# A change to a kernel

A Trainium2 kernel in raw Bass. Each change is traced through the code before it is run; then its result is given, and at the end why.

## The inputs

From the reference program:

~~~python
D_MODEL = 1024
BATCH = 1
SEQ = 256
DEPTH = 1
CHUNK = 64
D_SSM = D_MODEL // 2
SSM_GROUP = 16
N_GROUPS = D_SSM // SSM_GROUP
STATE = 64
N_HEADS = 8
HEAD_DIM = 64
D_ATTN = N_HEADS * HEAD_DIM
D_IN = D_SSM + 3 * D_ATTN
D_FF = 4 * D_MODEL
Q_BLOCK = 128
EPS = 1e-6
DT_MIN = 1e-3
DT_MAX = 1e-1
DEPTH_2 = 2
CONF_WIDTH = 512
CONF_KERNEL = 31
SC_WIDTH = 512
SC_KERNEL = 3
MLA_HEADS = 8
QK_NOPE = 64
QK_ROPE = 32
V_HEAD = 64
Q_LORA = 384
KV_LORA = 256
MLA_WIDTH = MLA_HEADS * V_HEAD
ROPE_THETA = 10000.0
N_BRANCH = 3
LN_EPS = 1e-5
RMS_EPS = 1e-6
DEEPNORM_ALPHA = (2 * DEPTH_2) ** 0.25
DEEPNORM_BETA = (8 * DEPTH_2) ** -0.25
ADA_SCALE = 0.5
IN_SIZES = (2 * CONF_WIDTH, CONF_WIDTH, 3 * SC_WIDTH, SC_WIDTH, Q_LORA, KV_LORA, QK_ROPE, MLA_WIDTH, N_BRANCH * D_MODEL)
D_IN_2 = 2 * CONF_WIDTH + CONF_WIDTH + 3 * SC_WIDTH + SC_WIDTH + Q_LORA + KV_LORA + QK_ROPE + MLA_WIDTH + N_BRANCH * D_MODEL
_drawn_inputs = setup_inputs
def setup_inputs(seed=0):
    out = dict(first_inputs(seed))
    for name, value in second_inputs(seed + 1).items():
        if name != "x":
            out[name + "_2"] = value
    return out
def setup_inputs(seed=0):
    import zlib
    import numpy as np
    out = dict(_drawn_inputs(seed))
    spreads = {}
    factors = {'norm_mix': 5.242,
     'A_re': 200.0,
     'A_im': 3.214,
     'log_dt': 3.423,
     'B_re': 4.565,
     'B_im': 4.572,
     'C_re': 4.59,
     'C_im': 4.588,
     'b_glu': 8.0,
     'b_gate': 8.0,
     'norm_mlp': 3.313,
     'norm_final': 2.754,
     'b_ada_2': 8.0,
     'conv_a_w_2': 3.494,
     'conv_a_b_2': 8.0,
     'ln_a_g_2': 8.0,
     'ln_a_b_2': 8.0,
     'w_a_out_2': 3.21,
     'q_norm_g_2': 8.0,
     'kv_norm_g_2': 8.0,
     'w_uq_2': 8.0,
     'w_ukv_2': 4.176,
     'w_c_out_2': 4.274}
    for name, (base, spread) in spreads.items():
        noise = np.random.default_rng([zlib.crc32(name.encode()), seed]).standard_normal(out[name].shape)
        drawn = base * np.exp(spread * noise) if base else spread * noise
        out[name] = __import__('jax').numpy.asarray(drawn.astype(out[name].dtype))
    for name, factor in factors.items():
        out[name] = (out[name] * factor).astype(out[name].dtype)
    return out
~~~

## The kernel

This version passes the check below. Parts that the changes do not touch are left out, as marked.

~~~python
import math
from contextlib import ExitStack
import numpy as np
import concourse.bass as bass
from concourse import mybir
F32 = mybir.dt.float32
F32R = mybir.dt.float32r
I32 = mybir.dt.int32
ALU = mybir.AluOpType
ACT = mybir.ActivationFunctionType
AX = mybir.AxisListType
P = 128
T = 256
D = 1024
KT = D // P
# ... lines 16 to 63 left out
def schedule():
# ... lines 65 to 77 left out
    def wide(job, layer, name, col, width, row=0):
        for n in range(width // 256):
            panel(job, layer, n, name, row, col + 256 * n, KT, 256, 1)
# ... lines 81 to 83 left out
    def step(kind, a=0, b=0):
        order.append((kind, a, b))
    def ada_panel(i):
        panel("ada", i // 12, i % 12, "w_ada_2", 0, 256 * (i % 12), KT, 256, 1, split=False)
# ... lines 88 to 125 left out
    for m in range(HEADS + 1):
# ... lines 127 to 152 left out
        panel("gate", 0, m, "w_gate", 0, 256 * m, KT, 256, 1)
# ... lines 154 to 187 left out
    for n in range(4):
        panel("out", 0, n, "w_out", 0, 256 * n, KT, 256, 1)
# ... lines 190 to 193 left out
    for c in range(chunks + 1):
        if c < chunks:
            for n in range(2):
                panel("ff1", 0, 2 * c + n, "w_ff1", 0, W * c + 256 * n, KT, 256, 1)
# ... lines 198 to 208 left out
    for l in range(LAYERS):
        panel("q_lat", l, 0, "w_in_2", 0, CQ, KT, 256, 1)
# ... lines 211 to 216 left out
        panel("q_lat", l, 1, "w_in_2", 0, CQ + 256, KT, 128, 1)
        panel("kv_lat", l, 0, "w_in_2", 0, CKV, KT, 256, 1)
        panel("k_rope", l, 0, "w_in_2", 0, CKR + ROPE - QK, KT, QK, 1)
# ... lines 220 to 237 left out
        between = [(job, at, n) for job, at in (("xb", XB), ("gc", GC), ("gb", GB), ("bg", BG), ("ag", AG)) for n in range(2)]
        for h in range(HEADS + 2):
# ... lines 240 to 243 left out
            job, at, n = between[h]
            panel(job, l, n, "w_in_2", 0, at + 256 * n, KT, 256, 1)
# ... lines 246 to 260 left out
        for n in range(4):
            panel("merge1", l, n, "w_in_2", 0, CM + D + 256 * n, KT, 256, 1)
# ... lines 263 to 267 left out
        for n in range(4):
            panel("merge2", l, n, "w_in_2", 0, CM + 2 * D + 256 * n, KT, 256, 1)
# ... lines 270 to 278 left out
        for n in range(4):
            panel("w_o", l, n, "w_o_2", 0, 256 * n, KT, 256, 1)
# ... lines 281 to 320 left out
def build(nc, t, out, marks, dry):
    ctx = ExitStack()
    with ctx:
        sems = {}
        counts = {}
        def sem(name):
            if name not in sems:
                sems[name] = ctx.enter_context(nc.semaphore(name))
                counts[name] = 0
            return sems[name]
# ... lines 331 to 335 left out
        def over(name, *key):
            sem(name)
            return 1 if dry and (name, *key) not in marks else marks[(name, *key)]
# ... lines 339 to 343 left out
        def landed(q):
            return sem(f"raw{q['index'] % RAW}"), 16 * (q["index"] // RAW + 1)
        def slot_free(q):
            return sem(f"raw_free{q['index'] % RAW}"), q["index"] // RAW + 1
        class Count:
            def __init__(self, own):
                self.own = own
                self.last = (sem(own), 0)
            def event(self, name, *key):
                s, _ = event(name, *key)
                self.last = (s, counts[name])
                return s, 1
            def step(self):
                return self.event(self.own)
            def bank_free(self, g):
                self.last = (sem(f"bank_free{g % 2}"), g // 2 + 1)
                return self.last[0], 1
        def sb(name, shape, dt=F32):
            return ctx.enter_context(nc.sbuf_tensor(name, shape, dt))
        def bank(name):
            return ctx.enter_context(nc.psum_tensor(name, [P, 512], F32))
        raw = sb("raw", [P, RAW, SLOT])
        w_hi = sb("w_hi", [P, HL, SLOT], F32R)
        w_lo = sb("w_lo", [P, HL, SLOT], F32R)
        u_hi = sb("u_hi", [P, KT, T], F32R)
        u_lo = sb("u_lo", [P, KT, T], F32R)
        v_hi = [sb("va_hi", [P, WT, T], F32R), sb("vb_hi", [P, WT, T], F32R)]
        v_lo = [sb("va_lo", [P, WT, T], F32R), sb("vb_lo", [P, WT, T], F32R)]
        h = sb("h", [P, KT, T])
        par = sb("par", [P, NPAR])
        ident = sb("ident", [P, P])
        ones = sb("ones", [P, P])
        ntri = sb("ntri", [P, P])
        nones = sb("nones", [P, P])
        mask1 = sb("mask1", [P, 384])
        neg1 = sb("neg1", [P, 384])
        mask2 = sb("mask2", [P, 384])
        rot = sb("rot", [P, ROPE])
        pos = sb("pos", [P, T], I32)
        rows5 = sb("rows5", [P, 5 * T])
        nmean, rcos, rsin = (rows5[:, T * i:T * i + T] for i in range(3))
# ... lines 385 to 390 stand in the diff
        rest_g = sb("rest_g", [P, KT])
        rest_b = sb("rest_b", [P, KT])
        sums = sb("sums", [P, 2, 2])
        nmax = sb("nmax", [P, 2, 2])
        mx = sb("mx", [P, 2, 2])
        rsum = sb("rsum", [P, 2, 2])
        AREA = 18110
        area = sb("area", [P, AREA])
        spot = [0]
        def cut(*shape):
            n = math.prod(shape)
            a = area[:, spot[0]:spot[0] + n]
            spot[0] += n
            assert spot[0] <= AREA, spot
            if len(shape) == 2:
                return a.rearrange("p (a b) -> p a b", a=shape[0])
            if len(shape) == 3:
                return a.rearrange("p (a b c) -> p a b c", a=shape[0], b=shape[1])
            return a
        def pair(ap):
            return ap.rearrange("p (a n) -> p a n", a=2)
        tmp = cut(KT, T)
        gates = cut(16, T)
        ussm = cut(WT, T)
        q1 = cut(WT, T)
        k1 = cut(WT, T)
        v1 = cut(2, W)
        merged = cut(KT, T)
        ct = cut(2, 4, P)
        bt = cut(2, 4, P)
        bst = merged[:, 0:2, :]
        bd = merged[:, 2:6, :].rearrange("p (a b) n -> p a (b n)", a=2)
        btmp = merged[:, 6:7, :].rearrange("p a n -> p (a n)")
        state6 = cut(2 * T)
        small = state6[:, 0:22 * 16].rearrange("p (a n) -> p a n", a=22)
        power = cut(8, 3, 16)
        xs = cut(4, 2, T)
        states = [xs[:, i] for i in range(4)] + [merged[:, 4:6, :], merged[:, 6:8, :], pair(state6), pair(rows5[:, 0:2 * T])]
        stick_w = cut(2, 384)
        stick_z = tmp[:, 4:7, :].rearrange("p a n -> p (a n)").rearrange("p (a n) -> p a n", a=2)
        stick = [stick_z[:, 0], stick_z[:, 1], stick_w[:, 0], stick_w[:, 1]]
# ... lines 432 to 435 left out
        spot[0] = KT * T
# ... lines 437 to 457 left out
        pg = [bank("pg0"), bank("pg1")]
# ... lines 459 to 462 left out
        def spread(ap, *shape):
            return ap.unsqueeze(1).broadcast_to(list(shape))
# ... lines 465 to 499 left out
        def sums_before(key):
            key = SUMS[SUMS.index(key) - 1]
            name = "ada" if key[0] == "ada" else "nmean" if key[0] in ("mean_a", "mean") else "root"
            return sem(name), over(name, 0) if key[0] == "ada" else over(name, ("lat_kv", key[1]) if key[0] == "lat" else key)
        def next_splits(at, ahead):
            passed = sum(q["split"] for q in PANELS[:at])
            within = RAW if PANELS[at]["split"] else 2
            while ahead[0] < min(passed + HL, len(SPLIT)) and SPLIT[ahead[0]]["index"] < at + within:
                yield SPLIT[ahead[0]]
                ahead[0] += 1
        def first_splits(n, ahead):
            while ahead[0] < n:
                yield SPLIT[ahead[0]]
                ahead[0] += 1
        block = ctx.enter_context(nc.Block())
        @block.sync
        def _(sp):
            for j in range(4):
                sp.dma_start(h[:, 2 * j:2 * j + 2, :], t["x_t"].rearrange("(k p) n -> p k n", p=P)[:, 2 * j:2 * j + 2, :]
                             ).then_inc(sem(f"x_landed{j}"), 16)
            for q in PANELS:
                n = q["index"] % RAW
                if q["index"] >= RAW:
                    sp.wait_ge(sem(f"raw_free{n}"), q["index"] // RAW)
                w = t[q["name"]][q["layer"], q["row"]:q["row"] + P * q["kt"], q["col"]:q["col"] + q["cols"]]
                sp.dma_start(slot(raw, q), w.rearrange("(k p) n -> p k n", p=P)).then_inc(sem(f"raw{n}"), 16)
            for j in range(4):
                sp.wait_ge(sem("affine"), over("affine", LAYERS - 1, 2 * j + 1))
                sp.dma_start(out.rearrange("(k p) n -> p k n", p=P)[:, 2 * j:2 * j + 2, :],
                             h[:, 2 * j:2 * j + 2, :]).then_inc(sem("stored"), 16)
            sp.wait_ge(sem("stored"), 4 * 16)
        @block.gpsimd
        def _(pool):
            c = Count("const")
            pool.dma_start(par[:, :], t["params"]).then_inc(sem("par_landed"), 16)
            pool.dma_start(bst, t["b_state"]).then_inc(sem("s5_landed"), 16)
            pool.dma_start(ct, t["c_state"]).then_inc(sem("s5_landed"), 16)
            pool.dma_start(pos[NOPE:QK, :], t["positions"].partition_broadcast(ROPE)).then_inc(sem("pos_landed"), 16)
            pool.memset(ones[:, :], 1.0).then_inc(*c.event("const", "ones"))
            pool.memset(nones[:, :], -1.0).then_inc(*c.step())
            pool.memset(ident[:, :], 0.0).then_inc(*c.step())
            pool.memset(mask1[:, :], 1.0).then_inc(*c.step())
            pool.memset(neg1[:, :], 0.0).then_inc(*c.step())
# ... lines 543 to 549 stand in the diff
                                      base=0, pattern=[[-1, P]], channel_multiplier=1).then_inc(*c.step())
            for lo, w in ((0, 256), (256, 128)):
                pool.affine_select(out=mask1[:, lo:lo + w], in_=mask1[:, lo:lo + w], compare_op=ALU.is_gt,
                                          fill=0.0, base=0, pattern=[[1, w]], channel_multiplier=-1).then_inc(*c.step())
                pool.affine_select(out=neg1[:, lo:lo + w], in_=neg1[:, lo:lo + w], compare_op=ALU.is_gt,
                                          fill=-BIG, base=0, pattern=[[1, w]], channel_multiplier=-1).then_inc(*c.step())
            for lo in (0, 256):
                pool.affine_select(out=mask2[:, lo:lo + P], in_=mask2[:, lo:lo + P], compare_op=ALU.is_ge,
                                          fill=-BIG, base=0, pattern=[[-1, P]], channel_multiplier=1).then_inc(*c.step())
            half_rope = ROPE // 2
            for sign, base in ((-1.0, -half_rope), (1.0, half_rope)):
                pool.wait_ge(*c.last)
                pool.affine_select(out=rot[NOPE:QK, :], in_=rot[NOPE:QK, :], compare_op=ALU.not_equal,
                                          fill=sign, base=base, pattern=[[-1, ROPE]], channel_multiplier=1).then_inc(*c.step())
            pool.wait_ge(*c.last)
            pool.memset(sums[:, :, :], 0.0).then_inc(*c.event("const", "all"))
            ahead = [0]
            def low_halves(some):
                for q in some:
                    pool.wait_ge(sem("w_hi"), over("w_hi", q["s"]))
                    if q["s"] >= HL:
                        past = SPLIT[q["s"] - HL]
                        pool.wait_ge(sem("groups"), past["g"] + past["groups"] - 1 + 1)
                    n = q["kt"] * q["cols"]
                    r, s = q["index"] % RAW, q["s"] % HL
                    pool.tensor_tensor(w_lo[:, s, 0:n], raw[:, r, 0:n], w_hi[:, s, 0:n].bitcast(F32),
                                       ALU.subtract).then_inc(sem(f"raw_free{r}"), 1)
            for kind, a, b in ORDER:
                if kind == "panel":
                    low_halves(next_splits(a, ahead))
                elif kind == "split_ahead":
                    low_halves(first_splits(a, ahead))
        @block.scalar
        def _(act):
            c = Count("act")
            ahead = [0]
            def fn(out_, in_, func, **kw):
                act.wait_ge(*c.last)
                return act.activation(out_, in_, func, **kw)
            def split_ahead(n, _):
                high_halves(first_splits(n, ahead))
            def silu(_, __):
                act.wait_ge(sem("par_landed"), 16)
                act.wait_ge(sem("const"), over("const", "all"))
                fn(silu_c[:, :], col("c", 0, KT), ACT.Sigmoid).then_inc(*c.event("c_sig"))
# ... lines 595 to 603 left out
            def take(g, dst, src, func=ACT.Copy, **kw):
                act.wait_ge(sem("groups"), g + 1)
                act.wait_ge(*c.last)
                act.activation(dst, src, func, **kw).then_inc(*c.bank_free(g))
            def square_root(key, region, mean_of, eps, which=0):
                act.wait_ge(sem("stats"), over("stats", ("lat", key[1]) if key[0] in ("lat_q", "lat_kv") else key))
                if key[0] != "norm" or key[1]:
                    act.wait_ge(sem("rstd"), over("rstd", ROOTS[ROOTS.index(key) - 1]))
                fn(root[:, which, :], p_s[:, region * T:region * T + T], ACT.Sqrt, bias=eps,
                   scale=1.0 / mean_of).then_inc(*c.event("root", key))
            def split(key, _):
                o = OPERANDS[key]
                if o["after"] is not None:
                    act.wait_ge(sem("groups"), o["after"] + 1)
                if isinstance(key, tuple) and key[0] == "u":
                    l = key[1]
                    act.wait_ge(sem("scale1"), over("scale1", l))
                    for j in range(KT):
                        if l == 0:
                            act.wait_ge(sem("h_rows"), over("h_rows", j))
                        else:
                            act.wait_ge(sem("ln_rows"), over("ln_rows", l - 1, j // 2))
                        fn(u_hi[:, j, :], h[:, j, :], ACT.Identity, bias=shift1[:, j:j + 1],
                           scale=scale1[:, j:j + 1]).then_inc(*(c.event("hi", key, j // 2) if j % 2 else c.step()))
                    return
                for j, (a, b) in enumerate(o["pieces"]):
                    if o["ready"] == "rows":
                        act.wait_ge(sem("rows"), over("rows", key, j))
                    elif o["ready"]:
                        act.wait_ge(sem("gt_used"), over("gt_used", find(o["ready"], key[1], j if len(o["pieces"]) > 1 else 1)["gt"]))
                    fn(o["hi"][:, a:b, :], o["src"][:, a:b, :], ACT.Copy).then_inc(*c.event("hi", key, j))
            def norm_squares(k, j):
                if k == 0:
                    act.wait_ge(sem(f"x_landed{j}"), 16)
                else:
                    for s, v in emptied([groups_of("out" if k == 1 else "ff2")[j - 4]]):
                        act.wait_ge(s, v)
                fn(tmp[:, 2 * j:2 * j + 2, :], h[:, 2 * j:2 * j + 2, :], ACT.Square).then_inc(*c.event("squares", ("norm", k), j))
            def norm(k, _):
                square_root(("norm", k), 0, D, RMS_EPS)
            def ada_take(i, _):
# ... lines 645 to 651 stand in the diff
                high_halves(next_splits(p, ahead))
                both = pair(pg[g % 2][:, :])
                if job == "ssm":
                    take(g, ussm[:, 2 * n:2 * n + 2, :], both)
                elif job == "q":
                    take(g, q1[:, 2 * n:2 * n + 2, :], both, scale=DH ** -0.5)
                elif job == "k":
                    take(g, k1[:, 2 * n:2 * n + 2, :], both)
                elif job == "v":
                    take(g, v1[:, :, 256 * n:256 * n + 256], both)
                elif job == "gate":
                    act.wait_ge(sem("groups"), g + 1)
                    fn(gates[:, 2 * n, :], both[:, 0, :], ACT.Sigmoid, bias=col("b_gate", 2 * n)).then_inc(*c.step())
                    take(g, gates[:, 2 * n + 1, :], both[:, 1, :], ACT.Sigmoid, bias=col("b_gate", 2 * n + 1))
                elif job == "glu":
                    for i in range(2):
                        b = pair(pg[(g + i) % 2][:, :])
                        act.wait_ge(sem("groups"), g + i + 1)
                        act.wait_ge(sem("lo"), over("lo", "y", 0))
                        fn(yt[:, 2 * i, :], b[:, 0, :], ACT.Sigmoid, bias=col("b_glu", 2 * i)).then_inc(*c.step())
                        take(g + i, yt[:, 2 * i + 1, :], b[:, 1, :], ACT.Sigmoid, bias=col("b_glu", 2 * i + 1))
                elif job == "ff1":
                    f, f2 = 4 * (n % 2), 4 * (n % 2) + 2
                    for s, v in emptied([g]):
                        act.wait_ge(s, v)
                    if n >= 2:
                        act.wait_ge(sem("ff_lo"), over("ff_lo", n - 2))
                    fn(tmp[:, f2:f2 + 2, :], tmp[:, f:f + 2, :], ACT.Square).then_inc(*c.step())
                    ch = n // 2
                    past = groups_of("ff2")[4 * (ch - 2) + 3] if ch >= 2 else groups_of("glu" if ch == 0 else "up_ssm")[-1]
                    act.wait_ge(sem("groups"), past + 1)
                    fn(v_hi[(ch + 1) % 2][:, 2 * (n % 2):2 * (n % 2) + 2, :], tmp[:, f2:f2 + 2, :], ACT.Copy).then_inc(*c.event("ff_hi", n))
                elif job == "q_lat":
                    take(g, q_lat[:, 2 * n:2 * n + q["cols"] // P, :], both[:, 0:q["cols"] // P, :])
                elif job == "kv_lat":
                    take(g, kv_lat, both)
                elif job == "k_rope":
                    take(g, kpe[NOPE:QK, :], pg[g % 2][NOPE:QK, 0:T])
                elif job == "a2":
                    take(g, acc[:, 2 * n:2 * n + 2, :], both, ACT.Sigmoid)
                elif job == "uq":
                    for i in range(2):
                        a = 4 * n + 2 * i
                        take(g + i, qf[0:QK, a:a + 2, :], pair(pg[(g + i) % 2][0:QK, :]))
                elif job == "ukv":
                    for i in range(4):
                        take(g + i, kf[0:NOPE, 2 * i:2 * i + 2, :], pair(pg[(g + i) % 2][0:NOPE, :]))
                    for i in range(2):
                        take(g + 4 + i, v2[:, i, :], pg[(g + 4 + i) % 2][:, :])
                elif job == "xb":
                    take(g, xbv[:, 2 * n:2 * n + 2, :], both)
                elif job in ("cg", "ag", "bg"):
                    gt_free(q["gt"])
                    act.wait_ge(sem("groups"), g + 1)
                    fn(gtmp[:, q["gt"] % 2, :], pg[g % 2][:, :], ACT.Sigmoid).then_inc(*c.event("sigmoid", q["gt"]))
                elif job in ("branch0", "branch1", "branch2"):
                    before = {"branch1": None, "branch2": "merge1", "branch0": "merge2"}[job]
                    for i in range(2):
# ... lines 710 to 712 left out
                        take(g + i, ybr[:, a:a + 2, :], pair(pg[(g + i) % 2][:, :]))
                elif job in ("merge0", "merge1", "merge2"):
                    gt_free(q["gt"])
                    take(g, gtmp[:, q["gt"] % 2, :], pg[g % 2][:, :], ACT.Sigmoid)
# ... lines 717 to 793 left out
            def ln_affine(l, _):
                for j in range(KT):
                    if l < LAYERS - 1:
                        act.wait_ge(sem("rows"), over("rows", ("u", l + 1), j // 2))
                        fn(h[:, j, :], h[:, j, :], ACT.Identity, bias=rest_b[:, j:j + 1],
                           scale=rest_g[:, j:j + 1]).then_inc(*(c.event("alpha_h", l + 1) if j == KT - 1 else c.step()))
# ... lines 800 to 813 left out
        def _(dve):
# ... lines 815 to 827 left out
            def take(g, out_, a, b, op):
                dve.wait_ge(sem("groups"), g + 1)
                dve.wait_ge(*c.last)
                dve.tensor_tensor(out_, a, b, op).then_inc(*c.bank_free(g))
# ... lines 832 to 841 left out
            def invert(key, which=0):
                dve.wait_ge(sem("root"), over("root", key))
                dve.wait_ge(*c.last)
                dve.reciprocal(rstd[:, which, :], root[:, which, :]).then_inc(*c.event("rstd", key))
            def norm(k, _):
# ... lines 847 to 852 left out
                for j in range(KT):
                    dve.wait_ge(*before)
                    dst = tmp[:, j, :] if k < 2 else h[:, j, :]
                    ins = dve.scalar_tensor_tensor(out=dst, in0=h[:, j, :], scalar=col(name, j), in1=rstd[:, 0, :],
                                                   op0=ALU.mult, op1=ALU.mult)
                    ins.then_inc(*(c.event("h_rows", j) if k == 2 else c.event("rows", key, j // 2) if j % 2 else c.step()))
# ... lines 859 to 887 left out
            def s5_prep(_, __):
# ... lines 889 to 924 left out
                fre = S(15).unsqueeze(2).broadcast_to(wide)
                fim = S(16).unsqueeze(2).broadcast_to(wide)
# ... lines 927 to 929 left out
                for comp, (x, y, op) in enumerate(((bre, bim, ALU.subtract), (bim, bre, ALU.add))):
                    tt(bt3, fre, x, ALU.mult).then_inc(*c.step())
                    tt(bt4, fim, y, ALU.mult).then_inc(*c.step())
                    for g2 in range(2):
                        rows = slice(64 * g2, 64 * g2 + 64)
# ... lines 935 to 959 left out
                    pair_done[r] = c.last
            pair_done = {}
            def scan_up(f, _):
                for r in range(FOUR * f, FOUR * f + FOUR):
                    pair_done[r] = (sem("bu_sb"), over("bu_sb", r))
                for k in range(LEVELS):
                    d = 1 << k
                    sweep_step(f, k, slice(2 * d - 1, T, 2 * d), slice(d - 1, T, 2 * d), False)
            def scan_down(f, _):
                for k in range(LEVELS - 2, -1, -1):
                    d = 1 << k
                    sweep_step(f, k, slice(3 * d - 1, T, 2 * d), slice(2 * d - 1, T - d, 2 * d), k == 0)
            def s5_y(f, _):
                dve.wait_ge(sem("cx"), over("cx", LAST_PAIR[f]))
                stt(yv[:, f, :], ussm[:, f, :], col("D_skip", f),
                    p_y[:, T * (f % 2):T * (f % 2) + T], ALU.mult, ALU.add).then_inc(*c.event("y_rows", f))
            def s5_inner(f, _):
                dve.wait_ge(sem("y_sq"), over("y_sq", f))
                ts(y1, y1, 0.044715, 1.0, ALU.mult, ALU.add).then_inc(*c.step())
                tt(y1, y1, yv[:, f, :], ALU.mult).then_inc(*c.event("y_inner", f))
            def s5_gelu(f, _):
                dve.wait_ge(sem("y_sig"), over("y_sig", f))
                tt(yv[:, f, :], yv[:, f, :], y1, ALU.mult).then_inc(*(c.event("rows", "y", 0) if f == WT - 1 else c.step()))
            def stick_soft(hd, _):
                dve.wait_ge(sem("log1p"), over("log1p", hd))
                stt(stick[1], p_z[:, 0:384], 0.0, stick[0], ALU.max, ALU.add).then_inc(*c.step())
                tt(stick[1], stick[1], mask1[:, :], ALU.mult).then_inc(*c.event("soft", hd))
            def stick_weights(hd, _):
                dve.wait_ge(sem("fails"), over("fails", hd))
                if hd >= 2:
                    dve.wait_ge(sem("o_stick"), over("o_stick", hd - 2))
                stt(stick[2 + hd % 2], p_c[:, 0:384], 0.0, neg1[:, :], ALU.min, ALU.add).then_inc(*c.event("logw", hd))
            def ada_end(part, _):
                first, end = ADA_PARTS[part]
                dve.wait_ge(sem("ada_turned"), over("ada_turned", end - 1))
                for l in range(LAYERS):
                    a, b = max(2 * first, 24 * l), min(2 * end, 24 * l + 24)
                    if a < b:
                        ps = p_s if part == 0 else p_c
                        tt(ada[:, l, a - 24 * l:b - 24 * l], ps[:, a:b], col(("b_ada", l), a - 24 * l, b - a),
                           ALU.add).then_inc(*(c.event("ada", part) if b == 2 * end else c.step()))
            def silu(_, __):
                dve.wait_ge(sem("c_sig"), over("c_sig"))
                tt(silu_c[:, :], silu_c[:, :], col("c", 0, KT), ALU.mult).then_inc(*c.event("silu_c"))
            def glu_mul(_, __):
                for s, v in emptied(groups_of("glu")):
                    dve.wait_ge(s, v)
                tt(yv, yv, yt, ALU.mult).then_inc(*c.event("rows", "yg", 0))
            def panel(p, _):
                q = PANELS[p]
                job, l, n, g = q["job"], q["layer"], q["n"], q["g"]
                both = pair(pg[g % 2][:, :])
                gt = pair(gtmp[:, q["gt"] % 2, :]) if q["gt"] is not None else None
                if job in ("up_attn", "up_ssm"):
                    for i in range(2):
                        a = 4 * n + 2 * i
                        b = pair(pg[(g + i) % 2][:, :])
                        if job == "up_attn":
                            take(g + i, merged[:, a:a + 2, :], b, gates[:, KT + a:KT + a + 2, :], ALU.mult)
                        else:
                            take(g + i, tmp[:, 0:2, :], b, gates[:, a:a + 2, :], ALU.mult)
                            tt(merged[:, a:a + 2, :], merged[:, a:a + 2, :], tmp[:, 0:2, :],
                               ALU.add).then_inc(*c.event("rows", "u1", a // 2))
                elif job == "out":
                    take(g, h[:, 2 * n:2 * n + 2, :], both, h[:, 2 * n:2 * n + 2, :], ALU.add)
                elif job == "ff2":
                    for i in range(2):
                        a = 4 * (n % 2) + 2 * i
                        take(g + i, h[:, a:a + 2, :], pair(pg[(g + i) % 2][:, :]), h[:, a:a + 2, :], ALU.add)
                elif job == "ff1":
                    f, ch = 4 * (n % 2), n // 2
                    dve.wait_ge(sem("groups"), g + 1)
                    dve.wait_ge(*c.last)
                    dve.tensor_scalar(tmp[:, f:f + 2, :], both, 0.0, None, ALU.max).then_inc(*c.bank_free(g))
                    dve.wait_ge(sem("ff_hi"), over("ff_hi", n))
                    half = slice(2 * (n % 2), 2 * (n % 2) + 2)
                    tt(v_lo[(ch + 1) % 2][:, half, :], tmp[:, f + 2:f + 4, :],
                       v_hi[(ch + 1) % 2][:, half, :].bitcast(F32), ALU.subtract).then_inc(*c.event("ff_lo", n))
                elif job == "a1":
                    for s, v in emptied(groups_of("a2", l)):
                        dve.wait_ge(s, v)
                    take(g, apad[:, 2 * n:2 * n + 2, CONV_A - 1:], both, acc[:, 2 * n:2 * n + 2, :], ALU.mult)
                elif job == "gc":
                    for s, v in emptied(groups_of("xb", l)):
                        dve.wait_ge(s, v)
                    take(g, bpad[:, 2 * n:2 * n + 2, CONV_B - 1:], both, xbv[:, 2 * n:2 * n + 2, :], ALU.mult)
                elif job == "gb":
                    take(g, bconv[:, 2 * n:2 * n + 2, :], both, bconv[:, 2 * n:2 * n + 2, :], ALU.mult)
                elif job in ("cg", "ag", "bg"):
                    dve.wait_ge(sem("sigmoid"), over("sigmoid", q["gt"]))
                    dst = {"cg": cgate, "ag": agate}[job][:, 2 * n:2 * n + 2, :] if job != "bg" else gt
                    take(g, dst, both, gt, ALU.mult)
                    if job == "bg":
                        tt(bconv[:, 2 * n:2 * n + 2, :], bconv[:, 2 * n:2 * n + 2, :], gt, ALU.mult).then_inc(*c.event("gt_used", q["gt"]))
                elif job in ("merge0", "merge1", "merge2"):
                    for s, v in emptied([g, find("branch%s" % job[-1], l, n // 2)["g"] + n % 2]):
                        dve.wait_ge(s, v)
                    a = slice(2 * n, 2 * n + 2)
# ... lines 1058 to 1071 left out
            def rope_tables(_, __):
# ... lines 1073 to 1075 left out
                rows = slice(NOPE, QK)
# ... lines 1077 to 1084 left out
            def modulate(l, _):
# ... lines 1086 to 1089 left out
                for j in range(KT):
# ... lines 1091 to 1096 left out
            def modulate_columns(l, _):
                gain, bias = col(("ln_g", l - 1), 0, KT), col(("ln_b", l - 1), 0, KT)
# ... lines 1099 to 1111 left out
            def rope(l, _):
                rows = slice(NOPE, QK)
# ... lines 1114 to 1120 left out
                for i in range(4):
                    b = (p_bu, p_z, p_c, p_o)[i]
                    a = slice(2 * i, 2 * i + 2)
# ... lines 1124 to 1127 left out
            def conv_a(l, part):
# ... lines 1129 to 1131 left out
                for k in range(first, min(first + CONV_STEP, CONV_A)):
                    for j in tiles:
                        w = col(("conv_a_w", l), 4 * k + j)
                        dve.wait_ge(*done[j])
                        if k == 0:
                            ins = dve.tensor_scalar(acc[:, j, :], apad[:, j, 0:T], w, col(("conv_a_b", l), j), ALU.mult, ALU.add)
                        else:
                            ins = dve.scalar_tensor_tensor(out=acc[:, j, :], in0=apad[:, j, k:k + T], scalar=w,
                                                           in1=acc[:, j, :], op0=ALU.mult, op1=ALU.add)
                        ins.then_inc(*(c.event("conv_a", l, j) if k == CONV_A - 1 else c.step()))
# ... lines 1142 to 1148 left out
            def scores(l, hd):
# ... lines 1150 to 1154 left out
                for i, (lo, hi) in enumerate(((0, P), (P, 3 * P))):
                    dve.wait_ge(*c.last)
                    dve.tensor_reduce(mx[:, b, i:i + 1], soft[:, b, lo:hi], AX.X, ALU.max).then_inc(*c.step())
# ... lines 1158 to 1201 left out
            dve.wait_ge(sem("const"), over("const", "all"))
# ... lines 1203 to 1205 left out
                         ada_end=ada_end, glu_mul=glu_mul, rope_tables=rope_tables, modulate=modulate, modulate_columns=modulate_columns,
                         latent_norm=latent_norm, rope=rope, conv_a=conv_a, conv_b=conv_b, scores=scores,
                         normalise=normalise, context=context, ln_a_mean=ln_a_mean, ln_a_var=ln_a_var,
                         ln_a_out=ln_a_out, ln_centre=ln_centre, ln=ln)
            for kind, a, b in ORDER:
                if kind in steps:
                    steps[kind](a, b)
        @block.tensor
        def _(pe):
            def sum_tiles(key, src, tiles, region):
                if SUMS.index(key):
                    pe.wait_ge(*sums_before(key))
                for j in range(tiles):
                    ins = pe.matmul(p_s[:, region * T:region * T + T], ones[:, :], src[:, j, :], start=j == 0,
                                    stop=j == tiles - 1)
                return ins
            def three(dst, w_h, w_l, x_h, x_l, first, last_):
                pe.matmul(dst, w_h, x_h, start=first, stop=False)
                pe.matmul(dst, w_h, x_l, start=False, stop=False)
                return pe.matmul(dst, w_l, x_h, start=False, stop=last_)
            def group_start(g):
                if g >= 2:
                    for s, v in emptied([g - 2]):
                        pe.wait_ge(s, v)
            begun = set()
            def blocks(q, g, widths, x_hi, x_lo, waits):
                wh, wl = slot(w_hi, q), slot(w_lo, q)
                group_start(g)
                for i, (a, m) in enumerate(widths):
                    for k in range(q["kt"]):
                        if i == 0 and k in waits:
                            pe.wait_ge(*waits[k])
                        ins = three(pg[g % 2][0:m, i * T:i * T + T], wh[:, k, a:a + m], wl[:, k, a:a + m],
                                    x_hi[:, k, :], x_lo[:, k, :], k == 0, k == q["kt"] - 1)
                ins.then_inc(sem("groups"), 1)
            def panel(p, _):
                q = PANELS[p]
                job, l, n, g = q["job"], q["layer"], q["n"], q["g"]
                if job == "ada":
                    pe.wait_ge(*landed(q))
                    pe.wait_ge(sem("silu_c"), over("silu_c"))
# ... lines 1247 to 1253 stand in the diff
                waits = {}
                if job == "ff2":
                    ch = n // 2
                    pe.wait_ge(sem("ff_lo"), over("ff_lo", 2 * ch + 1))
                    xh, xl = v_hi[(ch + 1) % 2], v_lo[(ch + 1) % 2]
                else:
                    key = operand_of(q)
                    o = OPERANDS[key]
                    waits = {a: (sem("lo"), over("lo", key, j)) for j, (a, b) in enumerate(o["pieces"])} if key not in begun else {}
                    begun.add(key)
                    xh, xl = o["hi"], o["lo"]
                if job == "v":
                    wh, wl = slot(w_hi, q), slot(w_lo, q)
                    group_start(g)
                    for tt in range(2):
                        for k in range(KT):
                            tok = slice(P * tt, P * tt + P)
                            dst = pg[g % 2][:, T * tt:T * tt + T]
                            pe.matmul(dst, xh[:, k, tok], wh[:, k, :], start=k == 0, stop=False)
                            pe.matmul(dst, xh[:, k, tok], wl[:, k, :], start=False, stop=False)
                            ins = pe.matmul(dst, xl[:, k, tok], wh[:, k, :], start=False, stop=k == KT - 1)
                    ins.then_inc(sem("groups"), 1)
                elif job == "uq":
                    for i in range(2):
                        blocks(q, g + i, [(QK * (2 * i + j), QK) for j in range(2)], xh, xl, waits if i == 0 else {})
                elif job == "ukv":
                    for i in range(4):
                        blocks(q, g + i, [(P * (2 * i + j), P) for j in range(2)], xh, xl, waits if i == 0 else {})
                    wh, wl = (slot(x, q).rearrange("p k (h m) -> p k h m", h=HEADS)[:, :, :, NOPE:P] for x in (w_hi, w_lo))
                    for tt in range(2):
                        group_start(g + 4 + tt)
                        dst = pg[(g + tt) % 2][:, :].rearrange("p (h m) -> p h m", h=HEADS)
                        tok = slice(P * tt, P * tt + P)
                        for k in range(q["kt"]):
                            pe.matmul(dst, xh[:, k, tok], wh[:, k], start=k == 0, stop=False)
                            pe.matmul(dst, xh[:, k, tok], wl[:, k], start=False, stop=False)
                            ins = pe.matmul(dst, xl[:, k, tok], wh[:, k], start=False, stop=k == q["kt"] - 1)
                        ins.then_inc(sem("groups"), 1)
                else:
                    for i in range(q["groups"]):
                        left = min(256, q["cols"] - 256 * i)
                        blocks(q, g + i, [(256 * i + P * j, min(P, left - P * j)) for j in range((left + P - 1) // P)],
                               xh, xl, waits if i == 0 else {})
            def sum_piece(key, src, j, region):
                if j == 0 and SUMS.index(key):
                    pe.wait_ge(*sums_before(key))
                for i in (2 * j, 2 * j + 1):
                    ins = pe.matmul(p_s[:, region * T:region * T + T], ones[:, :], src[:, i, :], start=i == 0, stop=i == KT - 1)
                if j == 3:
                    ins.then_inc(*event("stats", key))
            def norm_sums(k, j):
                pe.wait_ge(sem("squares"), over("squares", ("norm", k), j))
                sum_piece(("norm", k), tmp, j, 0)
            def ada_turn(i, _):
                q = find("ada", i // 12, i % 12)
                part = next(k for k, (a, b) in enumerate(ADA_PARTS) if i < b)
                ps = p_s if part == 0 else p_c
                if i == 0:
                    pe.wait_ge(*sums_before(("ada", 0)))
                elif i == ADA_PARTS[1][0]:
                    pe.wait_ge(sem("logw"), over("logw", HEADS - 1))
                elif part > 1 and i == ADA_PARTS[part][0]:
# ... lines 1316 to 1326 stand in the diff
                pe.wait_ge(sem("b_diag"), over("b_diag", 1, 1))
                for comp, b in enumerate((p_bu, p_z)):
                    for f in range(4):
                        ins = pe.transpose(b[:, P * f:P * f + P], bd[:, comp, P * f:P * f + P], ident[:, :])
                ins.then_inc(*event("bt_ps"))
            def bu(r, _):
                pe.wait_ge(sem("bt"), over("bt", 1))
                for s, v in emptied(groups_of("ssm")):
                    pe.wait_ge(s, v)
                if r != BU_ORDER[0]:
                    pe.wait_ge(sem("bu_sb"), over("bu_sb", BU_ORDER[BU_ORDER.index(r) - 1]))
                f, rows = r // 4, slice(32 * (r % 4), 32 * (r % 4) + 32)
                for comp in range(2):
                    ins = pe.matmul(p_bu[:, T * comp:T * comp + T], bt[rows, comp, f, :], ussm[rows, f, :],
                                    start=True, stop=True)
                ins.then_inc(*event("bu", r))
            def s5_out(r, _):
                pe.wait_ge(sem("scan"), over("scan", r))
                pe.wait_ge(sem("ct"), over("ct"))
                f, rows = r // 4, slice(32 * (r % 4), 32 * (r % 4) + 32)
                if f:
                    pe.wait_ge(sem("y_rows"), over("y_rows", f - 1))
                x = states[r % len(states)]
                for comp in range(2):
                    ins = pe.matmul(p_y[rows, T * (f % 2):T * (f % 2) + T], ct[:, comp, f, rows], x[:, comp, :],
                                    start=comp == 0, stop=comp == 1)
                ins.then_inc(*event("cx", r))
            def qk(dst, hd, stop):
                rows, f = slice(64 * (hd % 2), 64 * (hd % 2) + 64), hd // 2
                pe.matmul(dst[:, 0:T], k1[rows, f, 0:P], q1[rows, f, :], start=True, stop=stop)
            def qk_rest(dst, hd, stop):
                rows, f = slice(64 * (hd % 2), 64 * (hd % 2) + 64), hd // 2
                return pe.matmul(dst[:, T:T + P], k1[rows, f, P:T], q1[rows, f, P:T], start=True, stop=stop)
            def stick_scores(hd, _):
                for s, v in emptied(groups_of("q") + groups_of("k")):
                    pe.wait_ge(s, v)
                pe.wait_ge(sem("bt"), over("bt", 1))
                if hd:
                    pe.wait_ge(sem("soft"), over("soft", hd - 1))
                qk(p_z, hd, True)
                qk_rest(p_z, hd, True).then_inc(*event("z", hd))
# ... lines 1368 to 1376 left out
            def weighted_values(values, weights, hd):
                rows, at = slice(64 * (hd % 2), 64 * (hd % 2) + 64), T * (hd // 2 % 2)
                pe.matmul(p_o[rows, at:at + T], values[:, 0, DH * hd:DH * hd + DH], weights[:, 0:T], start=True, stop=False)
                return pe.matmul(p_o[rows, at + P:at + T], values[:, 1, DH * hd:DH * hd + DH], weights[:, T:T + P],
# ... lines 1381 to 1392 left out
            def rope(l, _):
                rows = slice(NOPE, QK)
# ... lines 1395 to 1414 left out
            def turn(l, hd):
# ... lines 1416 to 1418 left out
                for i in range(3):
                    ins = pe.transpose(p_c[:, P * i:P * i + P], soft[:, hd % 2, P * i:P * i + P], ident[:, :])
                ins.then_inc(*event("turned", l, hd))
# ... lines 1422 to 1441 left out
            pe.wait_ge(sem("const"), over("const", "ones"))
# ... lines 1443 to 1502 left out
~~~

## The check

Each version is built for the chip and then run in the instruction-level simulator with its race detector on. The run must end, and the outputs must be finite and agree with the reference within bounds. A version can fail by a data race, a semaphore race, a deadlock, NaN or inf, wrong values, a read of memory that it has not written, or a refusal by the build. The simulator fills memory that was never written with NaN and refuses most reads of bytes that still belong to an earlier tile. The race detector takes semaphore waits and drains, with what follows from them, as order. Queue order serves between TensorE's matmuls and transposes, except in the row-tile case below; on another engine it does not order a compute instruction's write after an earlier compute instruction's read, whatever the distance. It also counts as data races, when nothing orders them, two engines on one PSUM bank and 32-partition quadrant, reads included; two matmuls from different row tiles of one tiling mode into one bank and quadrant; and two Pool instructions in which different Q7 cores both read or both write the same 16 partitions, the cores being counted from each operand's start partition. A wait on an engine's compute instruction covers its earlier compute instructions. Most reads of SBUF or PSUM bytes last written under another tensor's name are refused, padding included.

## Change 1, to the kernel above

~~~diff
--- before.py
+++ after.py
@@ -385,6 +385,7 @@
         rstd = rows5[:, 3 * T:5 * T].rearrange("p (a n) -> p a n", a=2)
         root = sb("root", [P, 2, T])
         silu_c = sb("silu_c", [P, KT])
+        pick = sb("pick", [P, 1])
         ada = sb("ada", [P, LAYERS, 24])
         scale1 = sb("scale1", [P, KT])
         shift1 = sb("shift1", [P, KT])
@@ -543,7 +544,10 @@
             pool.memset(mask2[:, :], 0.0).then_inc(*c.step())
             pool.memset(ntri[:, :], -1.0).then_inc(*c.step())
             pool.memset(rot[:, :], 0.0).then_inc(*c.step())
+            pool.memset(pick[:, :], 0.0).then_inc(*c.step())
             pool.wait_ge(*c.last)
+            for j in range(4):
+                pool.memset(pick[32 * j:32 * j + 1, :], 1.0).then_inc(*c.step())
             pool.affine_select(out=ident[:, :], in_=ident[:, :], compare_op=ALU.not_equal, fill=1.0,
                                       base=0, pattern=[[-1, P]], channel_multiplier=1).then_inc(*c.step())
             pool.affine_select(out=ntri[:, :], in_=ntri[:, :], compare_op=ALU.is_ge, fill=0.0,
@@ -645,7 +649,7 @@
                 if i:
                     act.wait_ge(sem("ada_turned"), over("ada_turned", i - 1))
                 g = find("ada", i // 12, i % 12)["g"]
-                take(g, root[0:1, 1, :], pg[g % 2][0:1, 0:256])
+                take(g, root[:, 1, :], pg[g % 2][:, 0:256])
             def panel(p, _):
                 q = PANELS[p]
                 job, l, n, g = q["job"], q["layer"], q["n"], q["g"]
@@ -1247,7 +1251,8 @@
                     group_start(g)
                     w = slot(raw, q)
                     for k in range(KT):
-                        ins = pe.matmul(pg[g % 2][0:1, 0:256], silu_c[:, k:k + 1], w[:, k, :], start=k == 0, stop=k == KT - 1)
+                        strip = slice(32 * (k % 4), 32 * (k % 4) + 32)
+                        ins = pe.matmul(pg[g % 2][strip, 0:256], silu_c[:, k:k + 1].broadcast_to([P, 32]), w[:, k, :], start=k < 4, stop=k >= KT - 4)
                     ins.then_inc(sem("groups"), 1)
                     return
                 pe.wait_ge(*slot_free(q))
@@ -1316,11 +1321,12 @@
                     pe.wait_ge(sem("ada"), over("ada", part - 1))
                     if part == 3:
                         pe.wait_ge(sem("probs_t"), over("probs_t", 0, HEADS - 1))
+                pe.wait_ge(sem("const"), over("const", "all"))
                 for s, v in emptied([q["g"]]):
                     pe.wait_ge(s, v)
                 for j in range(2):
                     at = 2 * i + j
-                    ins = pe.matmul(ps[:, at:at + 1], root[0:1, 1, P * j:P * j + P], ones[0:1, 0:1], start=True, stop=True)
+                    ins = pe.matmul(ps[:, at:at + 1], root[:, 1, P * j:P * j + P], pick[:, :], start=True, stop=True)
                     ins.then_inc(*((sem(f"raw_free{q['index'] % RAW}"), 1) if j == 0 else event("ada_turned", i)))
             def s5_turn(_, __):
                 pe.wait_ge(sem("const"), over("const", "all"))
~~~

### Trace

1. Hunks in order.
- H1: new SBUF tensor `pick`, [128, 1] fp32.
- H2: Pool zeroes `pick` before `pool.wait_ge(*c.last)`, then four memsets of 1.0 on partitions 0, 32, 64, 96. All five step `const`.
- H3: `ada_take` copies `pg[g % 2][:, 0:256]` to `root[:, 1, :]` on 128 partitions instead of one.
- H4: each ada matmul writes 32-partition strip `k % 4` of `pg[g % 2]`, with a broadcast [128, 32] stationary operand, `start=k < 4`, `stop=k >= KT - 4`.
- H5: `ada_turn` waits on `const` "all" and contracts `root[:, 1, ...]` against `pick` over 128 partitions.

2. H1. The growth is 4 bytes per partition before padding. The total cannot be formed from the printed lines, so no sum is made.

3. H2, zero against ones. The zero memset is the ninth step, so `c.last` is (`const`, 9) at `pool.wait_ge(*c.last)`. The four memsets issue after it completes. They raise `const` to 10 through 13. The mark `over("const", "ones")` stays 1, and "all" comes from `marks`, so it moves by five with the count. The later waits use `c.last` and follow too.

4. H2, neighbours on Pool. No wait stands between the four memsets, nor between them and the first `affine_select`. The Trainium skill, "GPSIMD Engine Reference", says consecutive Pool instructions are no barrier between Q7 cores. Can two cores meet on the same 16 partitions here? The check counts cores from each operand's start partition.
- j=0: start 0, core 0, partition group 0-15.
- j=1: start 32, core 0, group 32-47.
- j=2: start 64, core 0, group 64-79.
- j=3: start 96, core 0, group 96-111.
Among themselves these use one core and four different groups, so they do not conflict.

5. The next instruction is `pool.affine_select(out=ident[:, :], ...)`, starting at partition 0 and spanning 128. Core 2 writes partitions 32-47, core 4 writes 64-79, core 6 writes 96-111. The j=1 memset writes group 32-47 through core 0. That gives two Pool instructions in which different cores both write the same 16 partitions. The rule as stated names partitions, not bytes, so `pick` against `ident` being different tensors does not exclude the pair.

6. Does any wait separate them? The last wait is `const` >= 9, before the loop. The next is `pool.wait_ge(*c.last)` inside the `half_rope` loop, after the selects on `ident`, `ntri`, `mask1`, `neg1` and `mask2`. So memsets j=1, 2, 3 are unordered with eight full-height selects. The original code has one comparable offset operand, `rot[NOPE:QK, :]`, and it has a wait before each select and one after, ahead of the `sums` memset. The new memsets have a wait before only. The j=1 memset and the `ident` select form a data race under the check's rule.

7. H4, accumulation with KT = 8. k=0 writes partitions 0-31 with start, and k=1, 2, 3 start strips 32-63, 64-95, 96-127. k=4 adds onto strip 0 and stops, and k=7 adds onto strip 3 and stops. Do the later starts clear strip 0's bits? The Trainium skill, "PSUM — Partial Sum Buffer", says a first matmul clears its bank only on the quadrants it writes, and that groups in different quadrants are independent. Strip j ends as term j plus term j+4 on all 32 rows. All eight matmuls contract over 128 partitions from partition 0, one row tile. Whether a step-0 stationary operand is accepted, the Trainium skill does not say; this stays open as a possible refusal.

8. H4, bank reuse. `group_start(g)` waits on `emptied([g - 2])`, and `take` posts `bank_free(g)` on the activation itself. The wider write lies in the same bank, so these lines cover it.

9. H3. `take` waits `groups` >= g + 1, posted by the k=7 matmul, which covers the earlier seven. All 128 partitions by 256 columns were written by the four strips. The overwrite of `root[:, 1, :]` for i >= 1 follows `ada_turned` i - 1, posted by the second reading matmul. `square_root` with `which=1` also writes these bytes; its caller and the order of steps are left out.

10. H5. `root[:, 1, 128j:128j+128]` is [128, 128] and `pick` is [128, 1], giving [128, 1] at column `2 * i + j` (0 and 1 for i=0, 46 and 47 for i=23). The sum takes rows 0, 32, 64, 96, one per strip, which is all eight terms; other rows are finite and multiplied by zero. `pick` is fully written before the read: "all" is posted by the `sums` memset, after a wait covering steps 9 to 13. That event precedes every `low_halves` wait on Pool, so the new wait adds no cycle.

11. Weighing. Arithmetic, PSUM flags and cross-engine waits hold. The missing order of step 6 is in the printed lines, sits in the constant setup at the start, and holds on every schedule. A refusal of the broadcast operand would come earlier but is only possible. The forecast is a data race between the offset `pick` memsets and the following `affine_select` instructions.

Verdict before the run: it fails with a data race (chance of passing: 17 in 100).

### Result

The version failed with a data race.

~~~text
RaceCondition: Serialization hazard (Pool instruction with Q7 core 0 writing SBUF partitions 32-47 then Pool instruction with Q7 core 2 writing SBUF partitions 32-47): the earlier instruction is Pool instruction #19 and engine Pool is only synchronized with Pool instructions through #17 when the current instruction issues; two Q7 cores both reading, or both writing, the same 16 SBUF partitions at the same time can corrupt data and hang the Pool engine (seen on trn2 hardware). Make the Pool engine wait for the earlier instruction's completion before it issues the current one.
Earlier instruction:
I-420 :  PL Memset out=[dt.float32@pick_set+32:[[1, 1], [1, 1]]] mode=Const constant=1065353216  update:S[const]++1
Current instruction:
I-423 :  PL TensorScalarAffineSelect out=[dt.float32@ident_set:[[128, 128], [1, 128]]] in=[R[Pool_val_1065353216_424], dt.float32@ident_set:[[128, 128], [1, 128]]] base=0 pattern=[[-1, 128]] channel_multiplier=1 compare_op=AluOpType.not_equal fill_value=nan  update:S[const]++1
~~~

## Trying a fix

Step 6 of the trace found this fault. Pool #19 (I-420) is its j=1 memset of `pick[32:33]`, and I-423 is the `ident` select. Synchronization reaches only #17, the zeroing of `pick`, leaving Q7 cores 0 and 2 unordered on partitions 32-47.

~~~diff
--- before.py
+++ after.py
@@ -549,4 +549,5 @@
             for j in range(4):
                 pool.memset(pick[32 * j:32 * j + 1, :], 1.0).then_inc(*c.step())
+            pool.wait_ge(*c.last)
             pool.affine_select(out=ident[:, :], in_=ident[:, :], compare_op=ALU.not_equal, fill=1.0,
                                       base=0, pattern=[[-1, P]], channel_multiplier=1).then_inc(*c.step())
~~~

After the loop `c.last` is (`const`, 13), so the added wait completes all four memsets before any full-height select issues. It covers j=2 and j=3 too, adds no increment and waits only on earlier Pool work, so no mark moves and no cycle forms. The risk left is what the first fault hid: the simulator's treatment of four interleaved strip groups in one bank, or the step-0 stationary operand. The printed flags and quadrants support a pass. Chance of passing: 87 in 100.

The patched version passed the check.

The run confirms that one wait after the loop orders all four `pick` memsets before every later select, so the patch cures the fault. It gives up only the overlap of these memsets with the selects. The strip matmuls and wider copy raised no fault, but no run tested those hunks alone, and the patched version was not run on a chip.

## Why change 1 failed

The deciding rule comes from the check and the message: Q7 cores are counted from each operand's start partition, and two of them may not both write the same 16 partitions unordered, even in different tensors. Before the change, the memsets ahead of the full-height selects all started at partition 0, and the wait stood between them and the selects. On trn2, such a meeting has been seen to corrupt data and hang the engine, as the message says; whether the cores meet depends on timing.

The trace in hindsight. Steps 5 and 6 decided it and hold. Step 4 took its core numbers from the check's rule. Step 7's open point about the step-0 stationary operand is settled for this check: the build accepted it, and the patched version passed with it. Step 9 left `square_root` with `which=1` open because its caller is left out, and step 10's last trip, i=23, was inferred from `i // 12`.

To carry over. When a change adds or moves a Pool compute instruction, count the Q7 cores of each operand from its start partition and compare them with the Pool instructions not ordered against it by a wait, before and after, whatever tensors they use. Different cores must not both write, or both read, the same 16 partitions. A wait before the added instruction does not order it against the one that follows.
